# A change to a kernel

A Trainium2 kernel in Tile for eight cores. Each change is traced through the code before it is run; then its result is given, and at the end why.

## The inputs

From the reference program:

~~~python
D_MODEL = 1024
BATCH = 1
SEQ = 1024
DEPTH = 1
D_MIX = D_MODEL
ROPE_THETA = 500000.0
Q_BLOCK = 128
NSA_HEADS = 8
NSA_KV_GROUPS = 2
NSA_HPG = NSA_HEADS // NSA_KV_GROUPS
NSA_HEAD_DIM = 64
NSA_ROPE_DIM = NSA_HEAD_DIM // 4
CMP_BLOCK = 32
CMP_STRIDE = 16
CMP_HIDDEN = 4 * NSA_HEAD_DIM
SLC_BLOCK = 64
SLC_TOPK = 16
WINDOW = 512
FORCE_SCORE = 1e9
MLA_HEADS = 8
MLA_NOPE_DIM = 64
MLA_ROPE_DIM = 32
MLA_V_DIM = 64
MLA_Q_RANK = 384
MLA_KV_RANK = 256
D_FF = 2816
ALPHA = (2.0 * DEPTH) ** 0.25
BETA = (8.0 * DEPTH) ** -0.25
N_MOD = 9
EPS = 1e-5
NSA_Q = NSA_HEADS * NSA_HEAD_DIM
NSA_KV = NSA_KV_GROUPS * NSA_HEAD_DIM
NSA_GATE = 3 * NSA_HEADS
IN_SIZES = [NSA_Q] + [NSA_KV] * 6 + [NSA_GATE, MLA_Q_RANK, MLA_KV_RANK, MLA_ROPE_DIM]
D_IN = sum(IN_SIZES)
kernel_name = "hymba_nsa_mla_macaron_deepnorm_adaln"
~~~

The reference program's inputs, by name, type and shape, before any split over the cores:

~~~text
x: bfloat16 [1, 1024, 1024]
c: bfloat16 [1, 1024]
w_ada: bfloat16 [1, 1024, 9216]
b_ada: bfloat16 [1, 9216]
ln_g: bfloat16 [1, 3, 1024]
ln_b: bfloat16 [1, 3, 1024]
ffn1_wg: bfloat16 [1, 1024, 2816]
ffn1_wu: bfloat16 [1, 1024, 2816]
ffn1_wd: bfloat16 [1, 2816, 1024]
w_in: bfloat16 [1, 1024, 1976]
cmp_k_pos: bfloat16 [1, 32, 64]
cmp_k_w1: bfloat16 [1, 2048, 256]
cmp_k_w2: bfloat16 [1, 256, 64]
cmp_v_pos: bfloat16 [1, 32, 64]
cmp_v_w1: bfloat16 [1, 2048, 256]
cmp_v_w2: bfloat16 [1, 256, 64]
mla_q_norm: bfloat16 [1, 384]
mla_kv_norm: bfloat16 [1, 256]
mla_w_uq: bfloat16 [1, 384, 768]
mla_w_ukv: bfloat16 [1, 256, 1024]
w_out: bfloat16 [1, 1024, 1024]
ffn2_wg: bfloat16 [1, 1024, 2816]
ffn2_wu: bfloat16 [1, 1024, 2816]
ffn2_wd: bfloat16 [1, 2816, 1024]
~~~

## The kernel

This version passes the check below. Lines that stand in the diff are not repeated here, as marked.

~~~python
import contextlib
import ml_dtypes
import numpy as np
import concourse.bass as bass
from concourse import mybir
AX = ("core_a", "core_b", "hbm")
BF, F16, F32 = mybir.dt.bfloat16, mybir.dt.float16, mybir.dt.float32
AF, OP = mybir.ActivationFunctionType, mybir.AluOpType
AXX = mybir.AxisListType.X
ALPHA = 2.0 ** 0.25
EPS = 1e-5
NEG = -1e30
# ... lines 13 to 19 stand in the diff
        inv = (np.float32(500000.0) ** (-np.arange(half, dtype=np.float32) / np.float32(half))).astype(np.float32)
        ang = pos * inv[None, :]
        return np.cos(ang).astype(np.float32), np.sin(ang).astype(np.float32)
    c8, s8 = cs(8)
    c16, s16 = cs(16)
    rope = np.concatenate([c8, c8, -s8, s8, c16, c16, -s16, s16], 1).astype(np.float32)
    a = np.arange(128)
    q, k = a[:, None], a[None, :]
    mq = np.where(k > q, NEG, 0.0)
    wq = np.where(k <= q, NEG, 0.0)
    n = np.arange(64)
# ... lines 31 to 41 stand in the diff
    nc = tc.nc
    PE, ACT, DVE, POOL, SP = nc.tensor, nc.scalar, nc.vector, nc.gpsimd, nc.sync
    out = outs[0]
    rope_np, cbf_np, cmt_np, idf_np, oh_np, kc1_np = tables()
    rope_d = nc.inline_tensor(rope_np, name="rope_d")
    cbf_d = nc.inline_tensor(cbf_np, name="cbf_d")
    cmt_d = nc.inline_tensor(cmt_np, name="cmt_d")
    idf_d = nc.inline_tensor(idf_np, name="idf_d")
    oh_d = nc.inline_tensor(oh_np, name="oh_d")
    kc1_d = nc.inline_tensor(kc1_np, name="kc1_d")
    pid = nc.sync.partition_id()
# ... lines 53 to 59 stand in the diff
            s.insert(axis, n)
            return ap.unsqueeze(axis).to_broadcast(s)
        def allgather(dst, src, pat):
            with tc.collective(replica_groups=G8, shared_outs=[dst], sems=1) as cc:
                (s,) = cc.sems
                inc = cc.remote_dma_broadcast_einops(dst, src, remote_sem=s, repeat=pat)
                cc.wait_inc(s, inc, acquire=[dst])
        def alltoall(dst, src):
            with tc.collective(replica_groups=G8, shared_outs=[dst], sems=1) as cc:
                (s,) = cc.sems
                inc = cc.remote_dma_broadcast_einops(dst, src, remote_sem=s, rearrange="R p S f -> S p R f")
# ... lines 71 to 77 stand in the diff
        csl = P.tile([128, 1], BF, name="csl")
        ctmp = P.tile([128, 1], F32, name="ctmp")
        rows = P.tile([128, 128], BF, name="rows")
        posr = P.tile([32, 128], BF, name="posr")
        cst = P.tile([128, 128], F32, name="cst")
        posT = P.tile([128, 32], BF, name="posT")
        ones = P.tile([128, 128], BF, name="ones")
        expo = P.tile([128, 128], F32, name="expo")
# ... lines 86 to 125 stand in the diff
        lg = [cst[:, 72 + 8 * i:80 + 8 * i] for i in range(3)]
        lb = [cst[:, 96 + 8 * i:104 + 8 * i] for i in range(3)]
        wi = ins["w_in"][0].rearrange("(k p) f -> p k f", p=128)
        def load_late_weights(wout):
            SP.dma_start(out=wuq[:], in_=ins["mla_w_uq"][0].rearrange("(k p) f -> p k f", p=128))
            SP.dma_start(out=wukv[:], in_=ins["mla_w_ukv"][0].rearrange("(k p) f -> p k f", p=128))
            for kind, nm in ((0, "k"), (1, "v")):
                for h in range(2):
# ... lines 134 to 157 stand in the diff
                for wi_, ws in ((0, gs), (1, us)):
                    for m in range(2):
                        for k in range(8):
                            PE.matmul(gu[:, wi_, m], ws[f][:, k, 128 * m:128 * m + 128], uT[:, k], start=k == 0, stop=k == 7)
                th = TMP.tile([128, 2, 128], F32, name="th")
                ACT.activation(th[:], gu[:, 0], AF.Tanh, scale=0.5)
                tg = TMP.tile([128, 2, 128], F32, name="tg")
                DVE.scalar_tensor_tensor(tg[:], th[:], 1.0, gu[:, 0], OP.add, OP.mult)
                DVE.tensor_tensor(hT[:, 2 * f:2 * f + 2], tg[:], gu[:, 1], OP.mult)
            y = ps.tile([128, 8, 128], F32, name="y", tag="y", bufs=1)
            for t in range(22):
                for k in range(8):
# ... lines 170 to 208 stand in the diff
            msend = P.tile([128, b - a], F32, name="msend%d" % part)
            mrecv = P.tile([128, 8, b - a], F32, name="mrecv%d" % part)
            DVE.tensor_copy(msend[:], pm[:, a:b])
# ... lines 212 to 219 stand in the diff
        DVE.tensor_scalar(der[:, 3], ga[2], 1.0, 0.25, OP.add, OP.mult)
        for l in range(2):
            a2, b2, ag, ab = (der[:, 4 + 4 * l + i] for i in range(4))
            DVE.scalar_tensor_tensor(a2, sc[l + 1], 1.0, lg[l], OP.add, OP.mult)
            DVE.scalar_tensor_tensor(b2, sc[l + 1], 1.0, lb[l], OP.add, OP.mult)
# ... lines 225 to 243 stand in the diff
        for k in range(8):
            SP.dma_start(out=win[:, k], in_=wi[:, k])
        load_late_weights(None)
        POOL.memset(send1[64:128, :, 0:384], 0.0)
        POOL.memset(send1[:, :, 576:578], 1.0)
        POOL.memset(send1[:, :, 642:643], 1.0)
        POOL.memset(send1[:, :, 646:648], 0.0)
        SP.dma_start(out=send1[64:67, :, 128:384], in_=oh_d[:, :, :])
# ... lines 252 to 260 stand in the diff
        for n in range(4):
            a, b = 512 * n, min(512 * n + 512, 1976)
            for k in range(8):
                PE.matmul(hp[:, a:b], uT[:, k], win[:, k, a:b], start=k == 0, stop=k == 7)
        hs = WP.tile([128, 20, 64], F16, name="hs")
        ACT.copy(hs[:].rearrange("p b d -> p (b d)"), hp[:, 0:1280])
        hv = hp[:, 0:1280].rearrange("p (b d) -> p b d", d=64)
        ra = WP.tile([128, 18, 16], F32, name="ra")
        rb = WP.tile([128, 18, 16], F32, name="rb")
        DVE.tensor_tensor(ra[:], hv[:, 0:18, 0:16], bc(rp[:, 0:16], 1, 18), OP.mult)
        DVE.tensor_tensor(rb[:, :, 0:8], hv[:, 0:18, 8:16], bc(rp[:, 16:24], 1, 18), OP.mult)
        DVE.tensor_tensor(rb[:, :, 8:16], hv[:, 0:18, 0:8], bc(rp[:, 24:32], 1, 18), OP.mult)
        DVE.tensor_tensor(hs[:, 0:10, 0:16], ra[:, 0:10], rb[:, 0:10], OP.add)
# ... lines 274 to 281 stand in the diff
        ACT.activation(scr[:, 0:256], hp[:, 1688:1944], AF.Square, accum_out=ssq[:, 1:2])
        DVE.tensor_scalar(ssq[:, 0:1], ssq[:, 0:1], 1.0 / 384, EPS, OP.mult, OP.add)
        DVE.tensor_scalar(ssq[:, 1:2], ssq[:, 1:2], 1.0 / 256, EPS, OP.mult, OP.add)
        POOL.tensor_tensor(ssq[:], ssq[:], expo[:, 0:2], OP.pow)
        cqn = WP.tile([128, 640], F16, name="cqn")
        DVE.tensor_scalar(cqn[:, 0:384], hp[:, 1304:1688], ssq[:, 0:1], None, OP.mult)
        DVE.tensor_scalar(cqn[:, 384:640], hp[:, 1688:1944], ssq[:, 1:2], None, OP.mult)
        tq = ps.tile([64, 8, 128], F16, name="tq", tag="t", bufs=2)
        for h in range(8):
            PE.transpose(tq[:, h], hs[:, h], idf[:])
        ACT.mul(send1[0:64, :, 0:128], tq[:], 0.125)
        tk = ps.tile([128, 6, 128], F16, name="tk", tag="t", bufs=2)
        for g in range(2):
            PE.transpose(tk[0:64, g], hs[:, 12 + g], idf[:])
            PE.transpose(tk[0:64, 2 + g], hs[:, 16 + g], idf[:])
            PE.transpose(tk[0:64, 4 + g], hs[:, 8 + g], idf[:])
            PE.transpose(tk[64:128, 4 + g], hs[:, 10 + g], idf[:])
        for g in range(2):
            r = slice(4 * g, 4 * g + 4)
            DVE.tensor_copy(send1[0:64, r, 128:256], bc(tk[0:64, g], 1, 4))
            ACT.copy(send1[0:64, r, 256:384], bc(tk[0:64, 2 + g], 1, 4))
            DVE.tensor_copy(send1[:, r, 384:512], bc(tk[:, 4 + g], 1, 4))
            POOL.tensor_copy(send1[:, r, 512:576], bc(hs[:, 14 + g], 1, 4))
            POOL.tensor_copy(send1[:, r, 578:642], bc(hs[:, 18 + g], 1, 4))
        alltoall(recv1[:], send1[:])
        tcq = ps.tile([128, 5, 128], F16, name="tcq", tag="t", bufs=2)
        for k in range(5):
            PE.transpose(tcq[:, k], cqn[:, 128 * k:128 * k + 128], idf[:])
        cqT = WP.tile([128, 5, 128], F16, name="cqT")
        for k in range(5):
            DVE.tensor_scalar(cqT[:, k], tcq[:, k], cst[:, 120 + k:121 + k], None, OP.mult)
        qp = ps.tile([128, 2, 512], F32, name="qp", tag="mm")
        for n in range(2):
            for k in range(3):
                PE.matmul(qp[:, n, 0:384], cqT[:, k], wuq[:, k, 384 * n:384 * n + 384], start=k == 0, stop=k == 2)
        qm = WP.tile([128, 8, 96], F16, name="qm")
        km = WP.tile([128, 8, 96], F16, name="km")
        mra = WP.tile([128, 9, 32], F32, name="mra")
        mrb = WP.tile([128, 9, 32], F32, name="mrb")
        for n in range(2):
            h4 = slice(4 * n, 4 * n + 4)
            qv = qp[:, n, 0:384].rearrange("p (h d) -> p h d", d=96)
            ACT.copy(qm[:, h4, 0:64], qv[:, :, 0:64])
            DVE.tensor_tensor(mra[:, h4], qv[:, :, 64:96], bc(rp[:, 32:64], 1, 4), OP.mult)
            DVE.tensor_tensor(mrb[:, h4, 0:16], qv[:, :, 80:96], bc(rp[:, 64:80], 1, 4), OP.mult)
            DVE.tensor_tensor(mrb[:, h4, 16:32], qv[:, :, 64:80], bc(rp[:, 80:96], 1, 4), OP.mult)
        DVE.tensor_tensor(mra[:, 8], hp[:, 1944:1976], rp[:, 32:64], OP.mult)
        DVE.tensor_tensor(mrb[:, 8, 0:16], hp[:, 1960:1976], rp[:, 64:80], OP.mult)
        DVE.tensor_tensor(mrb[:, 8, 16:32], hp[:, 1944:1960], rp[:, 80:96], OP.mult)
        DVE.tensor_tensor(qm[:, :, 64:96], mra[:, 0:8], mrb[:, 0:8], OP.add)
        DVE.tensor_tensor(km[:, :, 64:96], bc(mra[:, 8], 1, 8), bc(mrb[:, 8], 1, 8), OP.add)
        kv = ps.tile([128, 2, 512], F32, name="kv", tag="mm")
        for n in range(2):
            for k in range(2):
                PE.matmul(kv[:, n], cqT[:, 3 + k], wukv[:, k, 512 * n:512 * n + 512], start=k == 0, stop=k == 1)
        kvv = kv[:].rearrange("p n (h d) -> p (n h) d", d=128)
        ACT.copy(km[:, :, 0:64], kvv[:, :, 0:64])
        DVE.tensor_copy(send2[:, :, 256:320], kvv[:, :, 64:128])
        t1 = ps.tile([96, 8, 128], F16, name="t1", tag="t", bufs=2)
        for h in range(8):
            PE.transpose(t1[:, h], qm[:, h], idf[:])
        ACT.mul(send2[0:96, :, 0:128], t1[:], 96.0 ** -0.5)
        t2 = ps.tile([96, 8, 128], F16, name="t2", tag="t", bufs=2)
        for h in range(8):
            PE.transpose(t2[:, h], km[:, h], idf[:])
        DVE.tensor_copy(send2[0:96, :, 128:256], t2[:])
# ... lines 348 to 354 stand in the diff
        AP_ = A.__enter__()
        wout = AP_.tile([128, 8, 1024], BF, name="wout")
        for hf in range(2):
            SP.dma_start(out=wout[64 * hf:64 * hf + 64], in_=ins["w_out"][0, 512 * hf:512 * hf + 512, :].rearrange("(r p) f -> p r f", p=64))
        def sbank():
# ... lines 360 to 399 stand in the diff
        ngmm = AP_.tile([128, 8], F16, name="ngmm")
        o16 = AP_.tile([128, 8, 128], F16, name="o16")
        def segs(a, b, base):
            r = []
            while a < b:
                e = min(b, a + 4 - (a - base) % 4)
                r.append((a, e))
                a = e
            return r
        def smax(q, k, i, j0, edge, dst):
            s = sbank()
            for a, b in segs(j0, i + 1, j0):
                has_d, has_e = b == i + 1, edge and a == j0
                o = 128 * (a - j0)
                PE.matmul(s[:, o:o + 128 * (b - a)], q(i), k(a, b), start=True, stop=not (has_d or has_e))
                if has_e:
                    PE.matmul(s[:, 0:128], idb, wq, start=False, stop=not has_d)
                if has_d:
                    od = 128 * (i - j0)
                    PE.matmul(s[:, od:od + 128], idb, mq, start=False, stop=True)
            DVE.tensor_reduce(dst, s[:, 0:128 * (i + 1 - j0)], AXX, OP.max)
        def expT(qa, ka, j, j1, edge):
            s = sbank()
            for a, b in segs(j, j1, 0):
                has_d, has_e = a == j, edge and b == j1
                PE.matmul(s[:, 128 * a:128 * b], ka(j), qa(a, b), start=True, stop=not (has_d or has_e))
                if has_d:
# ... lines 427 to 433 stand in the diff
            ov = o[:, :, 0:260].rearrange("p b (i d) -> p b i d", d=65)
            r = AP_.tile([128, 8], F32, name="rr", bufs=2)
            rv = r[:].rearrange("p (b i) -> p b i", b=2)
            DVE.tensor_scalar(rv, ov[:, :, :, 64], 1e-30, None, OP.max)
            DVE.reciprocal(r[:], r[:])
            if gate is not None:
                DVE.tensor_tensor(r[:], r[:], gate, OP.mult)
            return ov, r
        def scaled(dst, ov, r):
            for b in range(2):
# ... lines 444 to 466 stand in the diff
        for i in range(8):
            PE.matmul(pm[64:67, 128 * i:128 * i + 128], ngm[:, i], idf[:], start=True, stop=True)
        DVE.tensor_copy(recv1[64:67, :, 0:128], pm[64:67, :].rearrange("p (i t) -> p i t", t=128))
        for i in range(8):
            smax(q2, k2, i, 0, False, mxm[:, i:i + 1])
        DVE.tensor_scalar(ngmm[:], mxm[:], -1.0, 60000.0, OP.mult, OP.min)
        pm2 = sbank()
        for i in range(8):
            PE.matmul(pm2[96:97, 128 * i:128 * i + 128], ngmm[:, i:i + 1], idf[:], start=True, stop=True)
        DVE.tensor_copy(recv2[96:97, :, 0:128], pm2[96:97, :].rearrange("p (i t) -> p i t", t=128))
        oacc = AP_.tile([128, 8, 64], F32, name="oacc")
        otmp = AP_.tile([128, 8, 64], F32, name="otmp")
        gate = lambda b: recv1[:, :, 643 + b]
        def branch(qa, ka, v, w):
            pts = [expT(qa, ka, j, min(8, j + w), w == 5 and j + 4 < 8) for j in range(8)]
            o = otile()
            for i in range(8):
                js = range(max(0, i - w + 1), i + 1)
                for j in js:
                    PE.matmul(o[:, i // 4, 65 * (i % 4):65 * (i % 4) + 65], pts[j][:, 128 * i:128 * i + 128], v(j), start=j == js[0], stop=j == i)
            return o
        o = branch(q1a, ksa, lambda j: recv1[:, j, 512:577], 8)
        ov, r = finish(o, gate(1))
        scaled(oacc, ov, r)
        o = branch(q1a, kwa, lambda j: recv1[:, j, 578:643], 5)
        ov, r = finish(o, gate(2))
        scaled(otmp, ov, r)
# ... lines 494 to 510 stand in the diff
        to = ps.tile([128, 8, 128], F16, name="to", tag="o", bufs=1)
        for i in range(8):
            PE.transpose(to[:, i], o16[:, i], idf[:])
        ACT.copy(sendo[:], to[:])
        alltoall(recvo[:], sendo[:])
        pc.__exit__(None, None, None)
        pd = tc.psum_pool(name="pd", bufs=1, reuse_waits="tile")
        ps = pd.__enter__()
        y2 = ps.tile([128, 8, 128], F32, name="y2", tag="y", bufs=1)
        for k in range(8):
# ... lines 521 to 528 stand in the diff
            DVE.tensor_scalar(xo[:, k], zt[:, k], lg[2][:, k:k + 1], lb[2][:, k:k + 1], OP.mult, OP.add)
        tx = ps.tile([128, 8, 128], BF, name="tx", tag="t", bufs=2)
        for k in range(8):
            PE.transpose(tx[:, k], xo[:, k], idb)
        xs = P.tile([128, 1024], BF, name="xs")
        ACT.copy(xs[:].rearrange("p (k f) -> p k f", k=8), tx[:])
        A.__exit__(None, None, None)
        L = tc.sbuf_pool(name="L", bufs=1, reuse_waits="tile")
        LP = L.__enter__()
        xall = LP.tile([128, 8, 1024], BF, name="xall")
        allgather(xall[:], xs[:], "R p f -> S p R f")
# ... lines 540 to 542 stand in the diff
~~~

## The check

Each version is built for the chip and then run in the instruction-level simulator with its race detector on. The run must end, and the outputs must be finite and agree with the reference within bounds. A version can fail by a data race, a semaphore race, a deadlock, NaN or inf, wrong values, a read of memory that it has not written, or a refusal by the build. The simulator fills memory that was never written with NaN and refuses most reads of bytes that still belong to an earlier tile. Tile gives a tile its slot at its first write; tiles of one tag take their slots in the order in which the code first writes them, while other ready work may be reordered; a deadlock over slots is found when the kernel is built.

## Change 1, to the kernel above

~~~diff
--- before.py
+++ after.py
@@ -13,7 +13,8 @@
 G8 = [list(range(8))]
 F1, F2 = 648, 322
 def input_shard_spec():
-    return {"x": (None, AX, None), "c": (None, AX), "w_ada": (None, AX, None)}
+    return {"c": (None, AX), "w_ada": (None, AX, None), "ffn1_wg": (None, None, AX), "ffn1_wu": (None, None, AX),
+            "ffn1_wd": (None, AX, None)}
 def tables():
     pos = np.arange(1024, dtype=np.float32)[:, None]
     def cs(half):
@@ -31,11 +32,12 @@
     cm = np.concatenate([np.where((16 * n[None, :] + 31 > 128 * i + q) | (n[None, :] == 63), NEG, 0.0) for i in range(8)], 1)
     cbf = np.concatenate([np.eye(128), mq, mq.T, wq, wq.T, cm], 1).astype(ml_dtypes.bfloat16)
     t = np.arange(1024)
-    cmt = np.where(16 * n[:, None] + 31 > t[None, :], NEG, 0.0).astype(ml_dtypes.bfloat16)
+    n2 = np.arange(128)[:, None]
+    cmt = np.where((16 * n2 + 31 > t[None, :]) | (n2 >= 63), NEG, 0.0).astype(ml_dtypes.bfloat16)
     oh = np.zeros((3, 8, 256), np.float16)
     oh[0, :, 0:128] = 1
     oh[1, :, 128:256] = 1
-    kc1 = np.zeros((3, 64), np.float16)
+    kc1 = np.zeros((3, 128), np.float16)
     kc1[2] = 1
     return rope, cbf, cmt, np.eye(128, dtype=np.float16), oh, kc1
 def kernel(tc, ins, outs):
@@ -53,7 +55,6 @@
     es = contextlib.ExitStack()
     with es:
         P = es.enter_context(tc.sbuf_pool(name="P", bufs=1))
-        FW = es.enter_context(tc.sbuf_pool(name="FW", bufs=1))
         TMP = es.enter_context(tc.sbuf_pool(name="TMP", bufs=2))
         def bc(ap, axis, n):
             s = list(ap.shape)
@@ -71,7 +72,7 @@
                 cc.wait_inc(s, inc, acquire=[dst])
         idf = P.tile([128, 128], F16, name="idf")
         cbf = P.tile([128, 640 + 512], BF, name="cbf")
-        cmt = P.tile([64, 1024], BF, name="cmt")
+        cmt = P.tile([128, 1024], BF, name="cmt")
         rp = P.tile([128, 96], F32, name="rp")
         xin = P.tile([128, 1024], BF, name="xin")
         cin = P.tile([128, 1], BF, name="cin")
@@ -86,40 +87,28 @@
         idb = cbf[:, 0:128]
         mq, mqt, wq, wqt = (cbf[:, 128 * i:128 * (i + 1)] for i in range(1, 5))
         cmq = cbf[:, 640:1152].rearrange("p (i n) -> p i n", n=64)
+        xown = ins["x"][0, bass.ds(pid * 128, 128), :]
         SP.dma_start(out=cin[:], in_=ins["c"][0, :].unsqueeze(1))
-        SP.dma_start(out=xin[:], in_=ins["x"][0])
-        SP.dma_start(out=cbf[:], in_=cbf_d[:, :])
-        SP.dma_start(out=idf[:], in_=idf_d[:, :])
-        SP.dma_start(out=rows[0:72, :], in_=ins["b_ada"][0].rearrange("(j p) -> j p", p=128))
-        SP.dma_start(out=rows[72:96, :], in_=ins["ln_g"][0].rearrange("l (k p) -> (l k) p", p=128))
-        SP.dma_start(out=rows[96:120, :], in_=ins["ln_b"][0].rearrange("l (k p) -> (l k) p", p=128))
-        SP.dma_start(out=rows[120:123, :], in_=ins["mla_q_norm"][0].rearrange("(k p) -> k p", p=128))
-        SP.dma_start(out=rows[123:125, :], in_=ins["mla_kv_norm"][0].rearrange("(k p) -> k p", p=128))
-        SP.dma_start(out=posr[:, 0:64], in_=ins["cmp_k_pos"][0])
-        SP.dma_start(out=posr[:, 64:128], in_=ins["cmp_v_pos"][0])
-        SP.dma_start(out=rp[:], in_=rope_d[bass.ds(pid * 128, 128), :])
-        SP.dma_start(out=cmt[:], in_=cmt_d[:, :])
+        ACT.dma_start(out=idb, in_=cbf_d[:, 0:128])
+        ACT.dma_start(out=rows[0:72, :], in_=ins["b_ada"][0].rearrange("(j p) -> j p", p=128))
+        ACT.dma_start(out=rows[72:96, :], in_=ins["ln_g"][0].rearrange("l (k p) -> (l k) p", p=128))
+        ACT.dma_start(out=rows[96:120, :], in_=ins["ln_b"][0].rearrange("l (k p) -> (l k) p", p=128))
+        ACT.dma_start(out=rows[120:123, :], in_=ins["mla_q_norm"][0].rearrange("(k p) -> k p", p=128))
+        ACT.dma_start(out=rows[123:125, :], in_=ins["mla_kv_norm"][0].rearrange("(k p) -> k p", p=128))
         DVE.memset(ones[:], 2.0 ** -10)
         DVE.memset(expo[:], -0.5)
         mod = P.tile([128, 72], F32, name="mod")
         der = P.tile([128, 14, 8], F32, name="der")
-        xT = P.tile([128, 8, 128], BF, name="xT")
         xa = P.tile([128, 8, 128], F32, name="xa")
         uT = P.tile([128, 8, 128], F16, name="uT")
-        zt = P.tile([128, 8, 128], F32, name="zt")
-        zz = P.tile([128, 8, 2, 128], BF, name="zz")
-        st = P.tile([128, 2, 128], F32, name="st")
-        hT = P.tile([128, 22, 128], F16, name="hT")
+        zt = P.tile([128, 8, 128], F16, name="zt")
+        zz = P.tile([128, 8, 128], BF, name="zz")
         wuq = P.tile([128, 3, 768], BF, name="wuq")
         wukv = P.tile([128, 2, 1024], BF, name="wukv")
         w1 = P.tile([128, 32, 256], BF, name="w1")
         w2 = P.tile([128, 2, 2, 64], BF, name="w2")
         send1 = P.tile([128, 8, F1], F16, name="send1")
-        recv1 = P.tile([128, 8, F1], F16, name="recv1")
         send2 = P.tile([128, 8, F2], F16, name="send2")
-        recv2 = P.tile([128, 8, F2], F16, name="recv2")
-        sendo = P.tile([128, 8, 128], F16, name="sendo")
-        recvo = P.tile([128, 8, 128], F16, name="recvo")
         sh = [mod[:, 24 * i:24 * i + 8] for i in range(3)]
         sc = [mod[:, 24 * i + 8:24 * i + 16] for i in range(3)]
         ga = [mod[:, 24 * i + 16:24 * i + 24] for i in range(3)]
@@ -134,24 +123,24 @@
                     SP.dma_start(out=w1[64 * kind:64 * kind + 64, 16 * h:16 * h + 16, :],
                                  in_=ins["cmp_%s_w1" % nm][0].rearrange("(l d) f -> d l f", d=64)[:, 16 * h:16 * h + 16, :])
                 SP.dma_start(out=w2[:, kind], in_=ins["cmp_%s_w2" % nm][0].rearrange("(m p) f -> p m f", p=128))
-        def ffn_weights(pre):
+        def ffn_weights(pre, FW):
             wg = ins[pre + "_wg"][0].rearrange("(k p) f -> p k f", p=128)
             wu = ins[pre + "_wu"][0].rearrange("(k p) f -> p k f", p=128)
             wd = ins[pre + "_wd"][0].rearrange("(t p) f -> p t f", p=128)
             gs, us, ds = [], [], []
             for f in range(11):
-                g = FW.tile([128, 8, 256], BF, name="wgt", tag="wg", bufs=4)
-                u = FW.tile([128, 8, 256], BF, name="wut", tag="wu", bufs=4)
+                g = FW.tile([128, 8, 256], BF, name="wgt", tag="wg", bufs=6)
+                u = FW.tile([128, 8, 256], BF, name="wut", tag="wu", bufs=6)
                 SP.dma_start(out=g[:], in_=wg[:, :, 256 * f:256 * f + 256])
                 SP.dma_start(out=u[:], in_=wu[:, :, 256 * f:256 * f + 256])
                 gs.append(g)
                 us.append(u)
             for t in range(11):
-                d = FW.tile([128, 2, 1024], BF, name="wdt", tag="wd", bufs=4)
+                d = FW.tile([128, 2, 1024], BF, name="wdt", tag="wd", bufs=3)
                 SP.dma_start(out=d[:], in_=wd[:, 2 * t:2 * t + 2, :])
                 ds.append(d)
             return gs, us, ds
-        def ffn(w, ps):
+        def ffn(w, ps, hT):
             gs, us, ds = w
             for f in range(11):
                 gu = ps.tile([128, 2, 2, 128], F32, name="gu", tag="gu", bufs=3)
@@ -170,39 +159,63 @@
                     PE.matmul(y[:, k], ds[t // 2][:, t % 2, 128 * k:128 * k + 128], hT[:, t], start=t == 0 and k % 4 == 0, stop=t == 21 and k % 4 == 3)
             return y
         def ln(y, gate, ps):
+            s = ps.tile([128, 2, 128], F32, name="s", tag="t", bufs=2)
             for k in range(8):
                 DVE.scalar_tensor_tensor(zt[:, k], y[:, k], gate[:, k:k + 1], xa[:, k], OP.mult, OP.add)
-            s = ps.tile([128, 2, 128], F32, name="s", tag="t", bufs=2)
-            ACT.copy(zz[:, :, 0], zt[:])
-            ACT.activation(zz[:, :, 1], zt[:], AF.Square)
+                if k % 2:
+                    ACT.activation(zz[:, k - 1:k + 1], zt[:, k - 1:k + 1], AF.Square)
             for k in range(8):
-                PE.matmul(s[:], ones[:], zz[:, k], start=k == 0, stop=k == 7)
-            ACT.copy(st[:], s[:])
+                PE.matmul(s[:, 0], ones[:], zt[:, k], start=k == 0, stop=k == 7)
+            for k in range(8):
+                PE.matmul(s[:, 1], ones[:], zz[:, k], start=k == 0, stop=k == 7)
             msq = TMP.tile([128, 128], F32, name="msq")
-            DVE.tensor_tensor(msq[:], st[:, 0], st[:, 0], OP.mult)
-            DVE.scalar_tensor_tensor(msq[:], st[:, 1], EPS, msq[:], OP.add, OP.subtract)
-            rs = TMP.tile([128, 128], F32, name="rs")
-            POOL.tensor_tensor(rs[:], msq[:], expo[:], OP.pow)
-            DVE.tensor_tensor(zt[:], zt[:], bc(st[:, 0], 1, 8), OP.subtract)
+            rs = TMP.tile([128, 128], F16, name="rs")
+            ACT.activation(msq[:], s[:, 0], AF.Square)
+            DVE.scalar_tensor_tensor(msq[:], s[:, 1], EPS, msq[:], OP.add, OP.subtract)
+            ACT.activation(msq[:], msq[:], AF.Ln)
+            ACT.activation(rs[:], msq[:], AF.Exp, scale=-0.5)
+            DVE.tensor_tensor(zt[:], zt[:], bc(s[:, 0], 1, 8), OP.subtract)
             DVE.tensor_tensor(zt[:], zt[:], bc(rs[:], 1, 8), OP.mult)
         pa = tc.psum_pool(name="pa", bufs=1)
         ps = pa.__enter__()
+        Fp = tc.sbuf_pool(name="F", bufs=1, side="right")
+        F = Fp.__enter__()
         early = tc.sbuf_pool(name="early", bufs=1)
         E = early.__enter__()
         wad = E.tile([128, 9216], BF, name="wad")
-        for a, b in ((0, 2048), (2048, 5632), (5632, 9216)):
+        wg1 = F.tile([128, 8, 352], BF, name="wg1")
+        wu1 = F.tile([128, 8, 352], BF, name="wu1")
+        wd1 = F.tile([128, 3, 1024], BF, name="wd1")
+        uF = F.tile([128, 8, 1024], F16, name="uF")
+        hF = F.tile([128, 3, 1024], F16, name="hF")
+        xv = ins["x"][0].rearrange("(t p) f -> p t f", p=128)
+        SP.dma_start(out=wad[:, 0:2048], in_=ins["w_ada"][0, :, 0:2048])
+        xps = []
+        for c in range(4):
+            xp_ = F.tile([128, 8, 256], BF, name="xp_", tag="xp", bufs=4)
+            SP.dma_start(out=xp_[:], in_=xv[:, :, 256 * c:256 * c + 256])
+            xps.append(xp_)
+        SP.dma_start(out=wg1[:], in_=ins["ffn1_wg"][0].rearrange("(k p) f -> p k f", p=128))
+        SP.dma_start(out=wu1[:], in_=ins["ffn1_wu"][0].rearrange("(k p) f -> p k f", p=128))
+        for a in (2048, 4400, 6800):
+            b = {2048: 4400, 4400: 6800, 6800: 9216}[a]
             SP.dma_start(out=wad[:, a:b], in_=ins["w_ada"][0, :, a:b])
-        w1f = ffn_weights("ffn1")
+        SP.dma_start(out=wd1[:, 0:2], in_=ins["ffn1_wd"][0, 0:256, :].rearrange("(t p) f -> p t f", p=128))
+        SP.dma_start(out=wd1[0:96, 2], in_=ins["ffn1_wd"][0, 256:352, :])
+        SP.dma_start(out=xin[:], in_=xown)
+        SP.dma_start(out=idf[:], in_=idf_d[:, :])
+        SP.dma_start(out=cbf[:, 128:1152], in_=cbf_d[:, 128:1152])
+        SP.dma_start(out=posr[:, 0:64], in_=ins["cmp_k_pos"][0])
+        SP.dma_start(out=posr[:, 64:128], in_=ins["cmp_v_pos"][0])
+        SP.dma_start(out=rp[:], in_=rope_d[bass.ds(pid * 128, 128), :])
+        SP.dma_start(out=cmt[:], in_=cmt_d[:, :])
         ACT.activation(ctmp[:], cin[:], AF.Tanh, scale=0.5)
         DVE.tensor_scalar(ctmp[:], ctmp[:], 0.5, 0.5, OP.mult, OP.add)
         DVE.tensor_tensor(csl[:], ctmp[:], cin[:], OP.mult)
         tr = ps.tile([128, 128], BF, name="tr", tag="t", bufs=2)
         PE.transpose(tr[:, 0:125], rows[0:125, :], idb[0:125, 0:125])
         DVE.tensor_copy(cst[:, 0:125], tr[:, 0:125])
-        tr2 = ps.tile([128, 128], BF, name="tr2", tag="t", bufs=2)
-        PE.transpose(tr2[:, 0:32], posr[:], idb[0:32, 0:32])
-        DVE.tensor_copy(posT[:], tr2[:, 0:32])
-        for part, (a, b) in enumerate(((0, 16), (16, 72))):
+        def mod_part(part, a, b):
             pm = ps.tile([128, 72], F32, name="pm", tag="t", bufs=2)
             for j in range(a, b):
                 PE.matmul(pm[:, j:j + 1], wad[:, 128 * j:128 * j + 128], csl[:], start=True, stop=True)
@@ -212,8 +225,43 @@
             allgather(mrecv[:], msend[:], "R p f -> S p R f")
             DVE.tensor_reduce(mod[:, a:b], mrecv[:].rearrange("p r f -> p f r"), AXX, OP.add)
             DVE.tensor_tensor(mod[:, a:b], mod[:, a:b], cst[:, a:b], OP.add)
-            if part == 0:
-                DVE.tensor_scalar(der[:, 0], sc[0], 1.0, None, OP.add)
+        mod_part(0, 0, 16)
+        DVE.tensor_scalar(der[:, 0], sc[0], 1.0, None, OP.add)
+        for k in range(8):
+            xp = ps.tile([128, 1024], BF, name="xp", tag="t", bufs=2)
+            for t in range(8):
+                PE.transpose(xp[:, 128 * t:128 * t + 128], xps[k // 2][:, t, 128 * (k % 2):128 * (k % 2) + 128], idb)
+            if k % 2:
+                DVE.tensor_scalar(uF[:, k], xp[:], der[:, 0, k:k + 1], sh[0][:, k:k + 1], OP.mult, OP.add)
+            else:
+                ACT.activation(uF[:, k], xp[:], AF.Identity, scale=der[:, 0, k:k + 1], bias=sh[0][:, k:k + 1])
+        MR = (128, 128, 96)
+        def gu_mm(gu, n, m, ks):
+            r = MR[m]
+            for k in ks:
+                for wi_, ws in ((0, wg1), (1, wu1)):
+                    PE.matmul(gu[0:r, wi_], ws[:, k, 128 * m:128 * m + r], uF[:, k, 512 * n:512 * n + 512], start=k == 0, stop=k == 7)
+        def gu_act(gu, n, m):
+            r = MR[m]
+            th = TMP.tile([128, 512], F16, name="th1")
+            ACT.activation(th[0:r], gu[0:r, 0], AF.Tanh, scale=0.5)
+            tg = TMP.tile([128, 512], F16, name="tg1")
+            DVE.scalar_tensor_tensor(tg[0:r], th[0:r], 1.0, gu[0:r, 0], OP.add, OP.mult)
+            DVE.tensor_tensor(hF[0:r, m, 512 * n:512 * n + 512], tg[0:r], gu[0:r, 1], OP.mult)
+        def gu_tile():
+            return ps.tile([128, 2, 512], F32, name="gu1", tag="gu", bufs=3)
+        gus = [gu_tile() for _ in range(3)]
+        for k in range(6):
+            for m in range(3):
+                gu_mm(gus[m], 0, m, (k,))
+        for m in range(3):
+            gu_mm(gus[m], 0, m, (6, 7))
+            gu_act(gus[m], 0, m)
+        for m in range(3):
+            g = gu_tile()
+            gu_mm(g, 1, m, range(8))
+            gu_act(g, 1, m)
+        mod_part(1, 16, 72)
         early.__exit__(None, None, None)
         DVE.tensor_scalar(der[:, 1], ga[0], 1.0, 0.25, OP.add, OP.mult)
         DVE.tensor_scalar(der[:, 2], ga[1], 1.0, None, OP.add)
@@ -225,19 +273,6 @@
             DVE.tensor_tensor(b2, b2, sh[l + 1], OP.add)
             DVE.tensor_scalar(ag, lg[l], ALPHA, None, OP.mult)
             DVE.tensor_scalar(ab, lb[l], ALPHA, None, OP.mult)
-        xp = ps.tile([128, 8, 128], BF, name="xp", tag="t", bufs=2)
-        for k in range(8):
-            PE.transpose(xp[:, k], xin[:, 128 * k:128 * k + 128], idb)
-        DVE.tensor_copy(xT[:], xp[:])
-        ACT.mul(xa[:], xT[:], ALPHA)
-        for k in range(8):
-            DVE.tensor_scalar(uT[:, k], xT[:, k], der[:, 0, k:k + 1], sh[0][:, k:k + 1], OP.mult, OP.add)
-        def post_ln(l):
-            a2, b2, ag, ab = (der[:, 4 + 4 * l + i] for i in range(4))
-            for k in range(8):
-                DVE.tensor_scalar(uT[:, k], zt[:, k], a2[:, k:k + 1], b2[:, k:k + 1], OP.mult, OP.add)
-                ACT.activation(xa[:, k], zt[:, k], AF.Identity, scale=ag[:, k:k + 1], bias=ab[:, k:k + 1])
-        y1 = ffn(w1f, ps)
         W = tc.sbuf_pool(name="W", bufs=1, reuse_waits="tile")
         WP = W.__enter__()
         win = WP.tile([128, 8, 1976], BF, name="win")
@@ -252,9 +287,57 @@
         POOL.memset(send2[96:128, :, 0:256], 0.0)
         POOL.memset(send2[96:97, :, 128:256], 1.0)
         POOL.memset(send2[:, :, 320:322], 1.0)
+        xo_ = ps.tile([128, 8, 128], BF, name="xo_", tag="t", bufs=2)
+        for k in range(8):
+            PE.transpose(xo_[:, k], xin[:, 128 * k:128 * k + 128], idb)
+        ACT.mul(xa[:], xo_[:], ALPHA)
+        tr2 = ps.tile([128, 128], BF, name="tr2", tag="t", bufs=2)
+        PE.transpose(tr2[:, 0:32], posr[:], idb[0:32, 0:32])
+        DVE.tensor_copy(posT[:], tr2[:, 0:32])
+        ACT.preload_act_table_set("natural_log_exp_and_others")
+        def post_ln(l):
+            a2, b2, ag, ab = (der[:, 4 + 4 * l + i] for i in range(4))
+            for k in range(8):
+                if k % 2:
+                    DVE.tensor_scalar(uT[:, k], zt[:, k], a2[:, k:k + 1], b2[:, k:k + 1], OP.mult, OP.add)
+                else:
+                    ACT.activation(uT[:, k], zt[:, k], AF.Identity, scale=a2[:, k:k + 1], bias=b2[:, k:k + 1])
+            for k in range(8):
+                POOL.tensor_scalar(xa[:, k], zt[:, k], ag[:, k:k + 1], ab[:, k:k + 1], OP.mult, OP.add)
+        yss = [F.tile([128, 8, 2, 128], F16, name="ys", tag="xp", bufs=4) for p in range(4)]
+        yrs = [F.tile([128, 8, 256], F16, name="yr%d" % p) for p in range(4)]
+        with tc.collective(replica_groups=G8, shared_outs=[t[:] for t in yrs], sems=4) as cc:
+            for p in range(4):
+                for n in range(2):
+                    yt = gu_tile()
+                    for c in range(2):
+                        k = 2 * p + c
+                        for t in range(3):
+                            r = MR[t]
+                            PE.matmul(yt[:, c], wd1[0:r, t, 128 * k:128 * k + 128], hF[0:r, t, 512 * n:512 * n + 512], start=t == 0, stop=t == 2)
+                    dst = yss[p][:, 4 * n:4 * n + 4].rearrange("p s c t -> p c s t")
+                    src = yt[:].rearrange("p c (s t) -> p c s t", t=128)
+                    if n:
+                        DVE.tensor_copy(dst, src)
+                    else:
+                        ACT.copy(dst, src)
+                inc = cc.remote_dma_broadcast_einops(yrs[p][:], yss[p][:].rearrange("p s c t -> p s (c t)"), remote_sem=cc.sems[p], rearrange="R p S f -> S p R f")
+                cc.wait_inc(cc.sems[p], inc, acquire=[yrs[p][:]])
+        y1 = gu_tile()[:].rearrange("p a (b t) -> p (a b) t", t=128)
+        for p in range(4):
+            for r in range(8):
+                PE.matmul(y1[:, 2 * p:2 * p + 2], idf[:], yrs[p][:, r], start=r == 0, stop=r == 7)
         ln(y1, der[:, 1], ps)
         post_ln(0)
         pa.__exit__(None, None, None)
+        Fp.__exit__(None, None, None)
+        FWp = tc.sbuf_pool(name="FW", bufs=1, side="right", reuse_waits="tile")
+        FW = FWp.__enter__()
+        hT = FW.tile([128, 22, 128], F16, name="hT")
+        recv1 = FW.tile([128, 8, F1], F16, name="recv1")
+        recv2 = FW.tile([128, 8, F2], F16, name="recv2")
+        sendo = FW.tile([128, 8, 128], F16, name="sendo")
+        recvo = FW.tile([128, 8, 128], F16, name="recvo")
         pb = tc.psum_pool(name="pb", bufs=1, reuse_waits="tile")
         ps = pb.__enter__()
         hp = ps.tile([128, 2048], F32, name="hp")
@@ -274,8 +357,11 @@
         DVE.tensor_tensor(hs[:, 12:14, 0:16], ra[:, 12:14], rb[:, 12:14], OP.add)
         DVE.tensor_tensor(hs[:, 16:18, 0:16], ra[:, 16:18], rb[:, 16:18], OP.add)
         gsg = WP.tile([128, 24], F32, name="gsg")
-        ACT.activation(gsg[:], hp[:, 1280:1304], AF.Tanh, scale=0.5)
-        DVE.tensor_scalar(send1[:, :, 643:646], gsg[:].rearrange("p (h b) -> p h b", b=3), 0.5, 0.5, OP.mult, OP.add)
+        DVE.tensor_scalar(gsg[:], hp[:, 1280:1304], -1.0, 80.0, OP.mult, OP.min)
+        ACT.activation(gsg[:], gsg[:], AF.Exp)
+        DVE.tensor_scalar(gsg[:], gsg[:], 1.0, None, OP.add)
+        DVE.reciprocal(gsg[:], gsg[:])
+        DVE.tensor_copy(send1[:, :, 643:646], gsg[:].rearrange("p (h b) -> p h b", b=3))
         ssq = WP.tile([128, 2], F32, name="ssq")
         scr = WP.tile([128, 384], F32, name="scr")
         ACT.activation(scr[:], hp[:, 1304:1688], AF.Square, accum_out=ssq[:, 0:1])
@@ -348,7 +434,7 @@
         alltoall(recv2[:], send2[:])
         pb.__exit__(None, None, None)
         W.__exit__(None, None, None)
-        w2f = ffn_weights("ffn2")
+        w2f = ffn_weights("ffn2", FW)
         pc = tc.psum_pool(name="pc", bufs=1, reuse_waits="tile")
         ps = pc.__enter__()
         A = tc.sbuf_pool(name="A", bufs=1, reuse_waits="tile")
@@ -360,40 +446,49 @@
             return ps.tile([128, 1024], F32, name="sb", tag="s", bufs=3)
         bh = AP_.tile([128, 4], F32, name="bh")
         kcv = AP_.tile([128, 1024], F16, name="kcv")
-        DVE.tensor_copy(kcv[:].rearrange("p (r t) -> p r t", t=128), recv1[:, :, 384:512])
         xb = AP_.tile([128, 4, 63], F32, name="xb")
+        hbs = [sbank(), sbank()]
+        for m in range(2):
+            for l in range(32):
+                for kind in range(2):
+                    rr = slice(64 * kind, 64 * kind + 64)
+                    PE.matmul(hbs[kind][:, m:m + 1], w1[rr, l, 128 * m:128 * m + 128], posT[rr, l:l + 1], start=l == 0, stop=l == 31)
         for kind in range(2):
-            rr = slice(64 * kind, 64 * kind + 64)
-            hb = sbank()
+            DVE.tensor_copy(bh[:, 2 * kind:2 * kind + 2], hbs[kind][:, 0:2])
+        POOL.tensor_copy(kcv[:].rearrange("p (r t) -> p r t", t=128), recv1[:, :, 384:512])
+        hids = [sbank(), sbank()]
+        for m in range(2):
+            for l in range(32):
+                for kind in range(2):
+                    rr = slice(64 * kind, 64 * kind + 64)
+                    PE.matmul(hids[kind][:, 64 * m:64 * m + 63], w1[rr, l, 128 * m:128 * m + 128], kcv[rr, l:l + 993:16], start=l == 0, stop=l == 31)
+        for kind in range(2):
             for m in range(2):
-                for l in range(32):
-                    PE.matmul(hb[:, 64 * m:64 * m + 1], w1[rr, l, 128 * m:128 * m + 128], posT[rr, l:l + 1], start=l == 0, stop=l == 31)
-            DVE.tensor_copy(bh[:, 2 * kind:2 * kind + 2], hb[:, 0:128].rearrange("p (m n) -> p m n", n=64)[:, :, 0])
-            hid = sbank()
-            for m in range(2):
-                for l in range(32):
-                    PE.matmul(hid[:, 64 * m:64 * m + 63], w1[rr, l, 128 * m:128 * m + 128], kcv[rr, l:l + 993:16], start=l == 0, stop=l == 31)
-            for m in range(2):
-                DVE.tensor_scalar(xb[:, 2 * kind + m], hid[:, 64 * m:64 * m + 63], bh[:, 2 * kind + m:2 * kind + m + 1], None, OP.add)
+                DVE.tensor_scalar(xb[:, 2 * kind + m], hids[kind][:, 64 * m:64 * m + 63], bh[:, 2 * kind + m:2 * kind + m + 1], None, OP.add)
         g1 = AP_.tile([128, 4, 63], F32, name="g1")
         DVE.tensor_tensor(g1[:], xb[:], xb[:], OP.mult)
         DVE.tensor_scalar(g1[:], g1[:], 0.044715, 1.0, OP.mult, OP.add)
         DVE.tensor_tensor(g1[:], g1[:], xb[:], OP.mult)
-        ACT.activation(g1[:], g1[:], AF.Tanh, scale=0.7978845608028654)
+        DVE.tensor_scalar(g1[:], g1[:], -2.0 * 0.7978845608028654, 80.0, OP.mult, OP.min)
+        ACT.activation(g1[:], g1[:], AF.Exp)
+        DVE.tensor_scalar(g1[:], g1[:], 1.0, None, OP.add)
+        DVE.reciprocal(g1[:], g1[:])
         gl = AP_.tile([128, 4, 63], F16, name="gl")
-        DVE.scalar_tensor_tensor(gl[:], g1[:], 1.0, xb[:], OP.add, OP.mult)
-        kcm = AP_.tile([67, 64], F16, name="kcm")
-        vcm = AP_.tile([64, 66], F16, name="vcm")
+        DVE.tensor_tensor(gl[:], g1[:], xb[:], OP.mult)
+        kcm = AP_.tile([128, 128], F16, name="kcm")
+        vcm = AP_.tile([128, 66], F16, name="vcm")
+        POOL.memset(kcm[:], 0.0)
+        POOL.memset(vcm[:], 0.0)
         SP.dma_start(out=kcm[64:67, :], in_=kc1_d[:, :])
-        DVE.memset(vcm[:, 64:66], 1.0)
+        POOL.memset(vcm[:, 64:66], 1.0)
         kp = sbank()
         for m in range(2):
             PE.matmul(kp[0:64, 0:63], w2[:, 0, m], gl[:, m], start=m == 0, stop=m == 1)
-        DVE.tensor_scalar(kcm[0:64, 0:63], kp[0:64, 0:63], 0.5, None, OP.mult)
+        DVE.tensor_copy(kcm[0:64, 0:63], kp[0:64, 0:63])
         vp = sbank()
         for m in range(2):
             PE.matmul(vp[0:63, 0:64], gl[:, 2 + m], w2[:, 1, m], start=m == 0, stop=m == 1)
-        DVE.tensor_scalar(vcm[0:63, 0:64], vp[0:63, 0:64], 0.5, None, OP.mult)
+        DVE.tensor_copy(vcm[0:63, 0:64], vp[0:63, 0:64])
         mx = AP_.tile([128, 8, 3], F32, name="mx")
         mxm = AP_.tile([128, 8], F32, name="mxm")
         ngm = AP_.tile([128, 8, 3], F16, name="ngm")
@@ -427,7 +522,7 @@
                     PE.matmul(s[:, 128 * j:128 * j + 128], idb, mqt, start=False, stop=not has_e)
                 if has_e:
                     PE.matmul(s[:, 128 * (j1 - 1):128 * j1], idb, wqt, start=False, stop=True)
-            pt = AP_.tile([128, 1024], F16, name="pt", tag="pt", bufs=12)
+            pt = AP_.tile([128, 1024], F16, name="pt", tag="pt", bufs=9)
             ACT.activation(pt[:, 128 * j:128 * j1], s[:, 128 * j:128 * j1], AF.Exp)
             return pt
         def finish(o, gate):
@@ -444,23 +539,23 @@
                 DVE.tensor_tensor(dst[:, 4 * b:4 * b + 4], ov[:, b, :, 0:64], bc(r[:, 4 * b:4 * b + 4], 2, 64), OP.mult)
         def otile():
             return ps.tile([128, 2, 512], F32, name="ob", tag="o", bufs=1)
-        q1 = lambda i: recv1[0:64, i, 0:128]
-        q1a = lambda a, b: recv1[0:67, a:b, 0:128]
-        ks_ = lambda a, b: recv1[0:64, a:b, 128:256]
-        kw_ = lambda a, b: recv1[0:64, a:b, 256:384]
-        ksa = lambda j: recv1[0:67, j, 128:256]
-        kwa = lambda j: recv1[0:67, j, 256:384]
-        q2 = lambda i: recv2[0:96, i, 0:128]
-        k2 = lambda a, b: recv2[0:96, a:b, 128:256]
-        q2a = lambda a, b: recv2[0:97, a:b, 0:128]
-        k2a = lambda j: recv2[0:97, j, 128:256]
+        q1 = lambda i: recv1[:, i, 0:128]
+        q1a = lambda a, b: recv1[:, a:b, 0:128]
+        ks_ = lambda a, b: recv1[:, a:b, 128:256]
+        kw_ = lambda a, b: recv1[:, a:b, 256:384]
+        ksa = lambda j: recv1[:, j, 128:256]
+        kwa = lambda j: recv1[:, j, 256:384]
+        q2 = lambda i: recv2[:, i, 0:128]
+        k2 = lambda a, b: recv2[:, a:b, 128:256]
+        q2a = lambda a, b: recv2[:, a:b, 0:128]
+        k2a = lambda j: recv2[:, j, 128:256]
         for i in range(8):
             smax(q1, ks_, i, 0, False, mx[:, i, 0:1])
             smax(q1, kw_, i, max(0, i - 4), i >= 4, mx[:, i, 1:2])
         sc_ = sbank()
+        PE.matmul(sc_[:, 0:512], idb, cbf[:, 640:1152], start=True, stop=False)
         for i in range(8):
-            PE.matmul(sc_[:, 64 * i:64 * i + 63], q1(i), kcm[0:64, 0:63], start=True, stop=False)
-            PE.matmul(sc_[:, 64 * i:64 * i + 63], idb, cmq[:, i, 0:63], start=False, stop=True)
+            PE.matmul(sc_[:, 64 * i:64 * i + 64], q1(i), kcm[:, 0:64], start=False, stop=i == 7)
         DVE.tensor_reduce(mx[:, :, 2:3], sc_[:, 0:512].rearrange("p (i n) -> p i n", n=64)[:, :, 0:63], AXX, OP.max)
         DVE.tensor_scalar(ngm[:], mx[:], -1.0, 60000.0, OP.mult, OP.min)
         pm = sbank()
@@ -494,17 +589,16 @@
         DVE.tensor_tensor(oacc[:], oacc[:], otmp[:], OP.add)
         s = sbank()
         for b in range(2):
-            PE.matmul(s[0:63, 512 * b:512 * b + 512], kcm[:, 0:63], q1a(4 * b, 4 * b + 4), start=True, stop=False)
-            PE.matmul(s[0:63, 512 * b:512 * b + 512], idb[0:63, 0:63], cmt[0:63, 512 * b:512 * b + 512], start=False, stop=True)
-        ptc = AP_.tile([64, 1024], F16, name="ptc")
-        ACT.activation(ptc[0:63, :], s[0:63, :], AF.Exp)
+            PE.matmul(s[:, 512 * b:512 * b + 512], kcm[:], q1a(4 * b, 4 * b + 4), start=True, stop=False)
+            PE.matmul(s[:, 512 * b:512 * b + 512], idb, cmt[:, 512 * b:512 * b + 512], start=False, stop=True)
+        ptc = AP_.tile([128, 1024], F16, name="ptc")
+        ACT.activation(ptc[:], s[:], AF.Exp)
         o = otile()
         for i in range(8):
-            PE.matmul(o[:, i // 4, 65 * (i % 4):65 * (i % 4) + 65], ptc[0:63, 128 * i:128 * i + 128], vcm[0:63, 0:65], start=True, stop=True)
+            PE.matmul(o[:, i // 4, 65 * (i % 4):65 * (i % 4) + 65], ptc[:, 128 * i:128 * i + 128], vcm[:, 0:65], start=True, stop=True)
         ov, r = finish(o, gate(0))
-        otmp2 = AP_.tile([128, 8, 64], F32, name="otmp2")
-        scaled(otmp2, ov, r)
-        DVE.tensor_tensor(o16[:, :, 0:64], oacc[:], otmp2[:], OP.add)
+        scaled(otmp, ov, r)
+        DVE.tensor_tensor(o16[:, :, 0:64], oacc[:], otmp[:], OP.add)
         o = branch(q2a, k2a, lambda j: recv2[:, j, 256:321], 8)
         ov, r = finish(o, None)
         scaled(o16[:, :, 64:128], ov, r)
@@ -521,8 +615,10 @@
             for r in range(8):
                 PE.matmul(y2[:, k], wout[:, r, 128 * k:128 * k + 128], recvo[:, r], start=r == 0, stop=r == 7)
         ln(y2, der[:, 2], ps)
+        ACT.preload_act_table_set("exp_and_others")
         post_ln(1)
-        y3 = ffn(w2f, ps)
+        y3 = ffn(w2f, ps, hT)
+        ACT.preload_act_table_set("natural_log_exp_and_others")
         ln(y3, der[:, 3], ps)
         xo = P.tile([128, 8, 128], BF, name="xo")
         for k in range(8):
@@ -540,3 +636,4 @@
         SP.dma_start(out=out[0].rearrange("(r p) f -> p r f", p=128), in_=xall[:])
         pd.__exit__(None, None, None)
         L.__exit__(None, None, None)
+        FWp.__exit__(None, None, None)
~~~

### Trace

**Step 1. Hunks in order.**
- Shard spec: `x` becomes whole on each core; `ffn1_wg`/`wu` split by column, `ffn1_wd` by row.
- Tables: `cmt` 128 rows, `kc1` 3x128.
- Pools and P tiles: `FW` leaves the outer stack; `zt` F16, `zz` BF; `xT`, `st` removed; `hT`, `recv1`, `recv2`, `sendo`, `recvo` leave P. Some loads move to ACT.
- `ffn_weights`: slots 6/6/3; `ffn` takes `hT`.
- `ln`: two sum groups in `s`, Ln and Exp instead of pow.
- New right pool `F`: `wg1`, `wu1`, `wd1`, `uF`, `hF`, tag "xp", `yr0..3`; tag "gu" of two banks.
- FFN1 by width slices, then a four-semaphore exchange, then identity sums into `y1`.
- Gates and the GELU via Exp; compression interleaved over `kind`; `kcm`, `vcm`, `ptc` on 128 rows; attention operands on 128 rows; `pt` 9 slots; table preloads.

**Step 2. Shards.** 2816/8 = 352, so `wg1 [128, 8, 352]` fits. `MR = (128, 128, 96)` sums to 352; `wd1[:, 0:2]` takes rows 0:256 and `wd1[0:96, 2]` rows 256:352. Rows 96:128 of slice 2 are never written; are they read? `wd1[0:r, t, ...]` and `hF[0:r, t, ...]` stop at r = 96, and `gu_act` writes `hF[0:r, m]`. No unwritten row is touched. `xown` uses `pid * 128`, the same index as `rope_d`.

**Step 3. PSUM of `pa`.** "gu" is [128,2,512] F32, two banks, times 3 = 6. Tag "t" is at most 2 KiB (`xp`, 1024 BF), times 2 = 2. Total 8 of 8. The first three `gu_tile()` are written in order m = 0, 1, 2 at k = 0; `gu_act` frees them before the next three are needed. Each `wi_` has its own bank, so the `start` at k == 0 of one cannot clear the other. The Trainium skill's PSUM page makes that clear cover a whole bank on the written quadrants. For `yt[:, c]`, one bank each again.

**Step 4. `uF`.** k = 0 reads `xps[0][:, t, 0:128]`, k = 3 reads `xps[1][:, t, 128:256]`, k = 7 `xps[3]`'s second half. Eight transposes fill 1024 token columns, and scale and shift are per feature partition. `der[:, 0]` follows `mod_part(0, 0, 16)`. `uF` agrees with the old modulation.

**Step 5. Exchange.** `yss[p][:, 4n:4n+4]` holds tokens 512n to 512n+511 as destinations 4n to 4n+3; with "p c s t" both sides are [128,2,4,128]. `R p S f -> S p R f` gives core S, for each R, its own 128 tokens with f = (c t). `y1[:, 2p:2p+2]` is 256 columns against `yrs[p][:, r]`, 256 columns. Last trip p = 3: blocks 6 and 7. Does p = 1's `start` spoil p = 0 in the same bank? p = 0's eight sums are written before it in PE order; a clear takes bits, not data. Each p has its own semaphore and destination, so no increment can serve another's wait. "ys" takes the four "xp" slots, 4096 bytes each, whose last readers are the transposes of Step 4.

**Step 6. Reuse of `F` by `FW`.** `recv1` now lies where `F` tiles were, and peers write it. Could a peer write while `yrs` is still read locally? `alltoall` passes `shared_outs=[dst]`, and `FW` opens with `reuse_waits="tile"`; `xall` in `L` is already received in a reused pool on those terms. The internals of that handshake, and when the source `yss` counts as sent, are not printed. Nothing printed shows a missing order.

**Step 7. SBUF bytes.**
- P: constants and rows to `der` 9728; `xa` 4096, `uT`, `zt`, `zz` 6144; `wuq` 4608, `wukv` 4096, `w1` 16384, `w2` 512; sends 15520; `msend`/`mrecv` 2592; `xo`, `xs` 4096. Sum 67776.
- TMP: (1024 x 4 + 512 + 256) x 2 = 9728. Together 77504.
- FW: 25248 + 24576 + 24576 + 12288 = 86688. Together 164192.
- W: 46080, giving 210272.
- A: `wout` 16384, `pt` 18432, `kcv`, `o16`, `oacc`, `otmp`, `ptc` 10240, `xb` and `g1` 2048, `gl` 512, `kcm` 256, `vcm` 160, small 320. Sum 48352, giving 212544.

The skill's SBUF page gives about 208 KiB. It fits, with about 300 bytes left. With `F` open beside W: 77504 + 72704 + 46080 = 196288.

**Step 8. `ln`.** `s[:, 0]` finishes before `s[:, 1]` starts in the same bank; its data stays. Each DVE instruction has at most one PSUM input. `ones` 2^-10 gives the means; `exp(-0.5 ln(var + EPS))` is the inverse root. F16 in `zt` holds normalised-scale values, and sums run in F32 PSUM. `POOL.tensor_scalar` on `xa` touches SBUF only. Ln and Exp share `natural_log_exp_and_others`, as the ScalarE page says.

**Step 9. 128-row operands.** Are rows 64:128 of `recv1` finite and zero in q? `POOL.memset(send1[64:128, :, 0:384], 0.0)` covers them, and `oh` puts rows 64:67 in the k columns only. At `smax` q's rows are zero, so the product is unchanged; `ngm` enters row 64:67 afterwards. `send2[96:128, :, 0:256]` is zeroed likewise, with row 96 of k at one. `kcm` is zeroed first, row 66 is ones, and columns 63:128 are masked by `n2 >= 63`, so `ptc` is 0 there. `vcm` rows 63:128 are zero or one. No NaN enters.

**Step 10. `sc_`.** The mask matmul starts 512 columns, one bank; then each i adds 64 columns with `start=False` on set bits. Column 63 stays masked and outside the `0:63` maximum.

**Step 11. Compression and slots.** `hbs` and `hids` need four "s" slots of 3: `hids[1]` waits for `hbs[0]`, freed by the `bh` copy, which depends on nothing later. The two row tiles write separate tiles, so never one bank while both tiles are live; where `hids[1]` takes the slot of `hbs[0]`, it waits for it. `hbs[kind][:, m:m + 1]` matches the copy of `0:2`. `pt` needs 8 live of 9; the previous branch's tiles are released by its own matmuls. `wg` with 6 slots waits for FFN2 at f = 6, and the `wout` load is free to go ahead as other ready work.

**Step 12. Values.** x·sigmoid(2u) equals 0.5x(1+tanh u), so dropping both 0.5 factors is right. The gate is 1/(1+exp(-h)), its exponent capped at 80, finite in F32. The 0.25 in `der[:, 1]` still meets a doubled `hF`.

**Step 13. Weighing.** No printed line yields a fault. The riskiest access is the peers' write into `recv1` over old `F` bytes, closed by `shared_outs=[dst]` with `reuse_waits="tile"`. After it come the margin of about 300 bytes and compute traced inside the collective. The forecast is a pass.

Verdict before the run: it passes the check (chance of passing: 75 in 100).

### Result

The version passed the check.

## Why change 1 passed

A near version produced NaN or inf:

~~~text
concourse.bass_interp.WorkerFailure: Worker process crashed during simulation: 1 (exit code 1), 2 (exit code 1), 3 (exit code 1), 4 (exit code 1), 5 (exit code 1), 6 (exit code 1), 7 (exit code 1), 8 (exit code 1)
Worker 1 raised bass_rust.NonfiniteError: dt.float32@g1_1229_set:[[252, 128], [1, 252]]_acted has 430 nonfinite elements, 1.3330853174603174%
(The other workers' errors are in this exception's `raised`, and on stderr.)
~~~

From that version to this one:

~~~diff
--- before.py
+++ after.py
@@ -358,5 +358,6 @@
         DVE.tensor_tensor(hs[:, 16:18, 0:16], ra[:, 16:18], rb[:, 16:18], OP.add)
         gsg = WP.tile([128, 24], F32, name="gsg")
-        ACT.activation(gsg[:], hp[:, 1280:1304], AF.Exp, scale=-1.0)
+        DVE.tensor_scalar(gsg[:], hp[:, 1280:1304], -1.0, 80.0, OP.mult, OP.min)
+        ACT.activation(gsg[:], gsg[:], AF.Exp)
         DVE.tensor_scalar(gsg[:], gsg[:], 1.0, None, OP.add)
         DVE.reciprocal(gsg[:], gsg[:])
@@ -469,5 +470,6 @@
         DVE.tensor_scalar(g1[:], g1[:], 0.044715, 1.0, OP.mult, OP.add)
         DVE.tensor_tensor(g1[:], g1[:], xb[:], OP.mult)
-        ACT.activation(g1[:], g1[:], AF.Exp, scale=-2.0 * 0.7978845608028654)
+        DVE.tensor_scalar(g1[:], g1[:], -2.0 * 0.7978845608028654, 80.0, OP.mult, OP.min)
+        ACT.activation(g1[:], g1[:], AF.Exp)
         DVE.tensor_scalar(g1[:], g1[:], 1.0, None, OP.add)
         DVE.reciprocal(g1[:], g1[:])
~~~

The exponential in the rewritten GELU is the place that could most easily have broken. The old code used `AF.Tanh`, which is bounded; the new code computes x times 1/(1+exp(-2u)), with u = 0.79788·x·(1+0.044715·x²). The cubic term makes the exponent large quickly: by arithmetic, an `xb` a little below -10 already puts it above about 88.7, where exp leaves the F32 range.

The near version called `ACT.activation(g1[:], g1[:], AF.Exp, scale=-2.0 * 0.7978845608028654)` with no bound. Its message names `g1`, 430 nonfinite elements of 128·252 = 32256, that is 1.333%. The check rejects inf on the way, so it does not help that 1/(1+inf) would give 0.

The passing version first runs `DVE.tensor_scalar(g1[:], g1[:], -2.0 * 0.7978845608028654, 80.0, OP.mult, OP.min)`. Then exp is at most about 5.5e34; adding 1 and taking the reciprocal stay finite, and the product with `xb` rounds to 0 in `gl`. The only elements changed are those whose factor is below about 2e-35, so the cap costs no accuracy.

The deciding rule comes from the check and the message: no NaN or inf in what an activation computes (the message's `_acted`), even if it goes only to an intermediate tile. That the cap on `g1` was needed rests on the near run; the repair also caps `gsg`, which the message does not name, so no run shows that cap to be needed. Behaviour on a chip: not run.

The trace in hindsight. The numbers recounted agree: step 7's 212544 of about 212,800 bytes leaves about 300, and step 3's banks total 8. But the trace did not close the place that the near run shows to be dangerous: step 12 checks the GELU only as an identity ("so dropping both 0.5 factors is right") and never follows the size of `g1`'s exponent or quotes its `OP.min`. Step 13 ranks the writes into `recv1` as the riskiest access instead. Step 6 rested on handshake internals that are not printed, and step 11 on Tile issuing the `wout` load ahead of waiting weight loads; the pass settles both for this build in the simulator.

To carry over. When a bounded activation such as tanh is rewritten through exp, follow the exponent's range, cubic terms included, and find the line that caps it before the exp; a final value that would be finite does not excuse an inf in between under this check.
